# A change to a kernel

A Trainium2 kernel in raw Bass. Each change is traced through the code before it is run; then its result is given, and at the end why.

## The inputs

From the reference program:

~~~python
D_MODEL = 1024
BATCH = 1
SEQ = 1024
DEPTH = 1
ATT_HEADS = 16
ATT_HEAD_DIM = 64
KV_LATENT = 128
IDX_HEADS = 8
IDX_DIM = 64
TOPK_MAX = 256
Q_BLOCK = 128
REL_BUCKETS = 32
REL_MAX_DIST = 128
SSM_INNER = 2 * D_MODEL
SSM_HEAD_DIM = 64
SSM_HEADS = SSM_INNER // SSM_HEAD_DIM
SSM_GROUPS = 4
SSM_HEADS_PER_GROUP = SSM_HEADS // SSM_GROUPS
SSM_STATE = 128
SSM_CONV = 4
SSM_CHUNK = 128
SSM_XBC = SSM_INNER + 2 * SSM_GROUPS * SSM_STATE
FFN_DIM = 2816
FFN_CONV = 3
EPS = 1e-6
IN_SPLITS = (
    ATT_HEADS * ATT_HEAD_DIM,
    KV_LATENT,
    IDX_HEADS * IDX_DIM,
    IDX_DIM,
    IDX_HEADS,
    SSM_INNER,
    SSM_XBC,
    SSM_HEADS,
    D_MODEL,
    D_MODEL,
)
IN_COLS = sum(IN_SPLITS)
MEM_TOKENS = 256
ROPE_THETA = 10000.0
RMS_EPS = 1e-6
NEG_INF = -1e30
MLA_HEADS = 8
Q_LORA = 256
KV_LORA = 128
MLA_NOPE = 64
MLA_ROPE = 32
MLA_QK = MLA_NOPE + MLA_ROPE
MLA_V = 64
MLA_W = MLA_HEADS * MLA_V
DIFF_HEADS = 4
DIFF_D = 32
DIFF_V = 2 * DIFF_D
MEM_HEADS = 4
def setup_inputs(seed=0):
    out = dict(first_inputs(seed))
    for name, value in second_inputs(seed + 1).items():
        if name != "x":
            out[name + "_2"] = value
    return out
def setup_inputs(seed=0):
    import zlib
    import numpy as np
    out = dict(_drawn_inputs(seed))
    spreads = {}
    factors = {'kv_norm': 5.002,
     'conv_ssm_b': 6.474,
     'conv_ffn_b': 7.479,
     'norm_g_2': 8.0,
     'mla_q_norm_g_2': 8.0,
     'mla_kv_norm_g_2': 8.0,
     'mla_qn_g_2': 8.0,
     'mla_kn_g_2': 8.0,
     'diff_qn_g_2': 8.0,
     'diff_kn_g_2': 8.0,
     'diff_lambda_2': 3.97,
     'diff_subln_g_2': 8.0,
     'mem_norm_g_2': 8.0,
     'mem_qn_g_2': 8.0,
     'mem_kn_g_2': 8.0}
    for name, (base, spread) in spreads.items():
        noise = np.random.default_rng([zlib.crc32(name.encode()), seed]).standard_normal(out[name].shape)
        drawn = base * np.exp(spread * noise) if base else spread * noise
        out[name] = __import__('jax').numpy.asarray(drawn.astype(out[name].dtype))
    for name, factor in factors.items():
        out[name] = (out[name] * factor).astype(out[name].dtype)
    return out
~~~

## The kernel

This version passes the check below. Parts that the changes do not touch are left out, as marked.

~~~python
import math
from contextlib import ExitStack
import numpy as np
import concourse.bass as bass
from concourse import mybir
F32 = mybir.dt.float32
BF16 = mybir.dt.bfloat16
I32 = mybir.dt.int32
F32R = mybir.dt.float32r
ALU = mybir.AluOpType
ACT = mybir.ActivationFunctionType
AX = mybir.AxisListType
P = 128
S = 1024
D = 1024
TT = S // P
KT = D // P
EPS = 1e-6
HEADS, HD = 16, 64
LAT = 128
IDXH = 8
TOPK = 256
INNER = 2048
SSMH = 32
GROUPS = 4
HPG = SSMH // GROUPS
CONV = 4
FFN = 2816
FT = FFN // P
XT = (INNER + 2 * GROUPS * 128) // P
O_Q, O_C, O_QI, O_KI, O_WI, O_Z, O_X, O_DT, O_GA, O_GS = (
    0, 1024, 1152, 1664, 1728, 1736, 3784, 6856, 6888, 7912)
BUCKETS, REL_MAX = 32, 128
MEMT = 256
MLAH, NOPE, ROPE, MQK = 8, 64, 32, 96
DH, DD = 8, 32
MEMH = 4
LAM0 = 0.8 - 0.6 * math.exp(-0.3 * 0)
THETA = 10000.0
BIG = 1e30
LOW, TAKEN, SPLIT = -3e38, -3.4e38, -3.2e38
Kf = 1024
W_SLOTS = 8
EXTRA_SLOTS = (12, 13, 14, 15)
def bucket_table():
    n = np.maximum(255 - np.arange(384), 0)
    exact = BUCKETS // 2
    large = exact + (np.log(np.maximum(n, 1).astype(np.float32) / exact)
                     / math.log(REL_MAX / exact) * (BUCKETS - exact)).astype(np.int32)
    b = np.where(n < exact, n, np.minimum(large, BUCKETS - 1))
    out = (b[None, :] == np.arange(BUCKETS)[:, None]).astype(np.float32)
    out[BUCKETS - 1] -= 1.0
    return out
def hybrid_two_blocks(nc, t):
    ctx = ExitStack()
    with ctx:
        def sb(name, shape, dt=F32):
            return ctx.enter_context(nc.sbuf_tensor(name, shape, dt))
        def sem(name):
            return ctx.enter_context(nc.semaphore(name))
        arena_at = -(-nc.sbuf_base // 32) * 32
        arena = sb("arena", [P, 49 * Kf])
        rounded_tiles = {}
        def rounded(off):
            if off not in rounded_tiles:
                rounded_tiles[off] = nc.alloc_sbuf_tensor_at(f"rounded{off}", [P, Kf], F32R,
                                                             offset=arena_at + int(off * Kf) * 4)
            return rounded_tiles[off][:, :]
        def at(off, *shape):
            o, n = int(off * Kf), int(np.prod(shape))
            v = arena[:, o:o + n]
            if len(shape) == 2:
                v = v.rearrange("p (a b) -> p a b", b=shape[1])
            if len(shape) == 3:
                v = v.rearrange("p (a b c) -> p a b c", b=shape[1], c=shape[2])
            return v
# ... lines 77 to 79 left out
        after = scan[:, 1, :]
        ones = scan[:, 2, :]
        strip = sb("strip", [P, S], BF16)
# ... lines 83 to 87 left out
        dt, adt = dtbuf[:, :, 0, :], dtbuf[:, :, 1, :]
        cosb = dtbuf[:, :, 0, 0:16]
        sinb = dtbuf[:, :, 0, 16:32]
        stat = sb("stat", [P, 256])
        neghalf = sb("neghalf", [P, 1])
        negmax = sb("negmax", [P, 4])
        rsum = sb("rsum", [P, 8])
        rinv = sb("rinv", [P, 8])
        lam = sb("lam", [P, 8])
        head_gain = sb("head_gain", [P, 2])
        r_dtb, r_alog, r_dskip = rows[:, 0:32], rows[:, 32:64], rows[:, 64:96]
        r_qn, r_kn = rows[:, 96:192], rows[:, 192:288]
        r_dqn, r_dkn = rows[:, 288:320], rows[:, 320:352]
        sub_gain, head_pair = rows[:, 352:353], rows[:, 354:356]
        r_mqn, r_mkn = rows[:, 416:480], rows[:, 480:544]
        ROWS = [("dt_bias", r_dtb), ("a_log", r_alog), ("d_skip", r_dskip),
                ("mla_qn_g_2", r_qn), ("mla_kn_g_2", r_kn), ("diff_qn_g_2", r_dqn),
                ("diff_kn_g_2", r_dkn), ("mem_qn_g_2", r_mqn),
                ("mem_kn_g_2", r_mkn)]
        COLS = [("conv_ssm_w", 0, 0, CONV * XT), ("conv_ssm_b", 0, 96, XT), ("norm_mix", 0, 120, KT),
# ... lines 108 to 110 left out
        COL_ROWS = [128, 88, 88, 44]
        N_CONSTS = len(COLS) + 4
        def dram(name, shape):
            return nc.dram_tensor(name, shape, F32, kind="Internal").ap()
# ... lines 115 to 121 left out
        psum = ctx.enter_context(nc.psum_tensor("psum", [P, 8, 512], F32))
# ... lines 123 to 127 left out
        tile_of, before = {}, {}
        def bank(name, n=1):
            b = turn[0] if turn[0] + n <= 8 else 0
            turn[0] = (b + n) % 8
            before[name] = owner[b:b + n]
            used[b] += 1
            owner[b:b + n] = [(b, used[b])] * n
            tile_of[name] = (b, used[b], n)
            return psum_of(name)
        def psum_of(name):
            b, _, n = tile_of[name]
            return psum[:, b, :] if n == 1 else psum[:, b:b + n, :].rearrange("p a b -> p (a b)")
        def full(name):
            return filled[tile_of[name][0]]
        def completed(name):
            return filled[tile_of[name][0]], tile_of[name][1]
        def empty(name):
            return evacuated[tile_of[name][0]]
        def written(name):
            return evacuated[tile_of[name][0]], tile_of[name][1] + 1
        def vacated(name, k=0):
            b, count = before[name][k]
            return evacuated[b], count + 1
# ... lines 151 to 157 left out
        def slot_at(i):
            return 41 + i if i < W_SLOTS else EXTRA_SLOTS[i - W_SLOTS]
# ... lines 160 to 174 left out
        def loaded(name):
            i, count = weights[name]
            return wslot_in[i], count
        def weight_at(name, n):
            base = at(slot_at(weights[name][0]), Kf)
            return base[:, 0:(Kf // n) * n].rearrange("p (a b) -> p a b", b=n)
        def split(name):
            return weights_split, split_order.index(name) + 1
        def parts_at(name, n):
            i = weights[name][0]
            return [rounded(slot_at(s))[:, 0:(Kf // n) * n].rearrange("p (a b) -> p a b", b=n) for s in (i + 1, i)]
        def kp(ap):
            return ap.rearrange("(k p) n -> p k n", p=P)
        w_in = kp(t["w_in"][0])
        w_in2 = kp(t["w_in_2"][0])
        def w_cols(name, w, k0, kn, lo, n, gate=0, split=False):
            weight(name, [(kn, n, 0, n, w[:, k0:k0 + kn, lo:lo + n])], gate, split)
        def w_wide(name, w, kn, lo, n, gate=0, split=False):
            for k in range(0, kn, 2):
                w_cols((name, k), w, k, 2, lo, n, gate, split)
# ... lines 195 to 197 left out
        C_N = LAT + IDXH + SSMH
# ... lines 199 to 233 left out
        for c, (lo, n) in enumerate(IN2):
# ... lines 235 to 252 left out
        exp_ready = sem("exp_ready")
        probs_ready = sem("probs_ready")
# ... lines 255 to 283 left out
        x3_out = sem("x3_out")
        pos_in = sem("pos_in")
        dn_spent = sem("dn_spent")
        angle = sem("angle")
        trig = sem("trig")
        w_small_in = sem("w_small_in")
        heads_ready = sem("heads_ready")
        sq_ready = sem("sq_ready")
        sq_made = sem("sq_made")
        out_done = sem("out_done")
        hT = at(0, KT, S)
        x_tok = at(8, TT, D)
        hs = at(16, 2, D)
        qT = at(8, KT, S)
        attT = qT
        zbuf = at(37.5, 4, 512)
        qiT, kiT = at(18, 4, S), at(22, S)
        ckvT = at(24, LAT * TT)
        score_off = {}
# ... lines 303 to 320 left out
        def rings(l_off, p_offs, pt_off):
            return ([at(l_off + n, S) for n in range(2)], [at(q, S) for q in p_offs],
                    [at(pt_off + n, S) for n in range(3)])
# ... lines 324 to 328 left out
        def xbc_at(j):
            return xsT[:, j, :] if j < 16 else bT[:, j - 16, :] if j < 20 else cT[:, j - 20, :]
# ... lines 331 to 357 left out
        memx, memT, memkv, kmT = (at(8, 2, D), at(10, KT, MEMT), at(40, 2, 512),
                                   scan[:, :, :].rearrange("p (a c) b -> p a (c b)", a=2))
# ... lines 360 to 363 left out
        pA, pB, zT = at(8, TT, 416), at(24, TT, 1024), at(32, KT, S)
        trigT = [at(13 + 0.125 * n, TT, 16) for n in range(5)]
        invf, posf, pos_i = at(13.75, 16), at(13.8125, TT), at(13.875, TT).bitcast(I32)
        lamv = at(14, 4, 32)
        dsq = at(14.5, 768)
        vM = at(12, TT, 512)
        qTm, kTm = at(0, MLAH, S), at(16, MLAH, S)
        cqT, ckv2T = at(41, 2, S), at(43, S)
        wuq, wukv = at(44, 2, 768), at(45.5, D)
        qtok, ktok = [at(46.5, 768), at(48, 768)], [at(47.25, 768), at(11.25, 768)]
        htmp = at(48.75, 256)
        probs2 = [at(off, S) for off in (47, 48, 8, 9, 10, 11)]
        pT2 = [at(41, 4, 512), at(43, 8, 512)]
        odT, odsq, rs_wide = at(16, 2, S), at(18, 2, S), at(20, 2, TT, P)
        xo = at(24, TT, D)
        y2hi, y2lo = [[rounded(off + k) for k in range(KT)] for off in (0, 32)]
        stat_col, stat_n, stat_at = {}, {}, {}
        squared_n = {}
        def chain(name, col, width, by_act=False):
            stat_n[name] = len(stat_n) + 1
            stat_at[name] = (col, width)
# ... lines 385 to 416 left out
        def high(name):
            return high_made, part_order.index(name) + 1
        def parts(name):
            return parts_made, part_order.index(name) + 1
        def down_step(c, k):
            return c * (FT - 1) + k + 1
        def stat_of(name, k=None):
            col, width = stat_at[name]
            return stat[:, col:col + width] if k is None else stat[:, col + k:col + k + 1]
        def rooted(name):
            return rstd_ready, stat_n[name]
        def bc(ap, n, axis=2):
            shape = list(ap.shape)
            return ap.unsqueeze(axis).broadcast_to(shape[:axis] + [n] + shape[axis:])
        block = ctx.enter_context(nc.Block())
        def chunks(n):
            return [(lo, min(n, lo + 512)) for lo in range(0, n, 512)]
        def unit(ph, i, nk, q, k, v, **more):
            return dict(ph=ph, i=i, nk=nk, q=q, k=k, v=v, **more)
        units1 = []
        for i in range(TT):
            for h in range(HEADS):
                r, j = 64 * (h % 2), h // 2
                units1.append(unit(
                    "a", i, i + 1, qT[r:r + 64, j, i * P:(i + 1) * P],
                    lambda lo, hi, r=r, j=j: kT[r:r + 64, j, lo:hi],
                    lambda b, h=h: v[:, b, h * 64:h * 64 + 64], h=h,
                    mask=strip[:, (7 - i) * P:S] if i < 2 else negmask[:, score_off[i]:score_off[i] + (i + 1) * P]))
        N1 = len(units1)
        subs2 = []
        for h in range(MLAH):
            for i in range(TT):
                subs2.append(unit(
                    "m", i, i + 1, qTm[0:MQK, h, i * P:(i + 1) * P],
                    lambda lo, hi, h=h: kTm[0:MQK, h, lo:hi],
                    lambda b, h=h: vM[:, b, (h // 2) * P:(h // 2 + 1) * P], h=h, mask=strip[:, (7 - i) * P:S]))
        for h in range(DH // 2):
            for i in range(TT):
                for m in (2 * h, 2 * h + 1):
                    r, j = 32 * (m % 4), m // 4
                    subs2.append(unit(
                        "d", i, i + 1, pB[r:r + 32, i, j * P:(j + 1) * P],
                        lambda lo, hi, r=r, j=j: pB[r:r + 32, lo // P:hi // P, 256 + j * P:256 + (j + 1) * P],
                        lambda b, h=h: pB[:, b, 512 + (h // 2) * P:512 + (h // 2 + 1) * P], h=h, m=m,
                        mask=strip[:, (7 - i) * P:S]))
        for h in range(MEMH):
            for i in range(TT):
                r, j = 64 * (h % 2), h // 2
                subs2.append(unit(
                    "e", i, 2, pB[r:r + 64, i, 768 + j * P:768 + (j + 1) * P],
                    lambda lo, hi, r=r, j=j: kmT[r:r + 64, j, lo:hi],
                    lambda b, h=h: memkv[:, b, 256 + (h // 2) * P:256 + (h // 2 + 1) * P], h=h, mask=strip[:, 0:256]))
        def first_map(u):
            return u["ph"] == "d" and u["m"] % 2 == 0
        def sweep_of(u):
            return "PV", u["ph"], u["h"], u["i"] // 4
        blocks2 = [n for n, u in enumerate(subs2) if not first_map(u)]
        sweeps2 = [n for n in blocks2 if subs2[n]["i"] % 4 == 3]
        T_LAG, PV_LAG = 3, 5
        def probs_slot(n):
            return n % len(probs2)
        def sweep_before(n):
            done = [m for m in sweeps2 if m < n and subs2[m]["i"] // 4 == subs2[n]["i"] // 4]
            return sweep_of(subs2[done[-1]]) if done else None
        turned_at = {n + T_LAG: n for n in blocks2}
        summed_at = {n + PV_LAG: n for n in sweeps2}
        STEPS2 = len(subs2) + PV_LAG + 2
        pair_end = {j: max(n for n in sweeps2 if subs2[n]["ph"] == "d" and subs2[n]["h"] == 2 * j + 1) + PV_LAG + 1
                    for j in range(2)}
        def last_group(u):
            return (u["nk"] - 1) // 4
        def end_phase(eng):
            eng.drain()
            eng.sem_inc(phase_done, 1)
        @block.tensor
        def _(pe):
            def mm(out, lhsT, rhs, start=True, stop=True):
                return pe.matmul(out, lhsT, rhs, start=start, stop=stop)
            def tr(out, src):
                n = src.shape[0]
                return pe.transpose(out, src, ident[0:n, 0:n])
            def four(name, blocks):
                out = bank(name)
                pe.wait_ge(*vacated(name))
                for n, src in enumerate(blocks):
                    last = tr(out[:, n * P:(n + 1) * P], src)
                last.then_inc(full(name), 1)
# ... lines 504 to 529 left out
            def three(out, whigh, wlow, xhigh, xlow, first, last):
                mm(out, whigh, xlow, first, False)
                mm(out, whigh, xhigh, False, False)
                return mm(out, wlow, xhigh, False, last)
# ... lines 534 to 575 left out
            def attend(units, base, after_block):
                n = len(units)
                pending = None
                for s in range(n + 4):
# ... lines 580 to 590 left out
                    if 0 <= s - 2 < n:
                        u, g = units[s - 2], base + s - 2
                        probs = A1[1][g % 3]
                        pe.wait_ge(exp_ready, g + 1)
                        for grp in range(last_group(u) + 1):
                            out = bank(("T", g, grp))
                            pe.wait_ge(*vacated(("T", g, grp)))
                            for b in range(4 * grp, min(4 * grp + 4, u["nk"])):
                                last = tr(out[:, (b - 4 * grp) * P:(b - 4 * grp + 1) * P], probs[:, b * P:(b + 1) * P])
                            last.then_inc(full(("T", g, grp)), 1)
                    if 0 <= s - 3 < n:
                        u, g = units[s - 3], base + s - 3
                        pT = A1[2][g % 3]
                        pe.wait_ge(*written(("T", g, last_group(u))))
                        out = bank(("O", g))
                        pe.wait_ge(*vacated(("O", g)))
# ... lines 607 to 621 left out
            def norm_tiles(key, src, n0, tiles, before=None):
                for tt in tiles:
                    pe.wait_ge(scaled, n0 + tt + 1)
                    for half in range(2):
                        four((key, tt, half), [src[:, tt % 2, (4 * half + n) * P:(4 * half + n + 1) * P] for n in range(4)])
# ... lines 627 to 689 left out
            def att_transposed(i):
                pe.wait_ge(*written(("O", HEADS * i + HEADS - 1)))
                for half in range(2):
                    four(("aT", i, half), [att[:, 0, (4 * half + n) * P:(4 * half + n + 1) * P] for n in range(4)])
# ... lines 694 to 734 left out
            NG = TT * GROUPS
# ... lines 736 to 862 left out
                        last.then_inc(full((key, tt - 1, half)), 1)
            end_phase(pe)
            pe.wait_ge(phase_done, 4 * 9)
            for s in range(STEPS2):
                if s < len(subs2):
                    u, name = subs2[s], ("S", N1 + s)
                    out = bank(name, 1 if u["nk"] <= 4 else 2)
                    pe.wait_ge(*vacated(name))
                    pe.wait_ge(*vacated(name, -1))
                    for lo, hi in chunks(u["nk"] * P):
                        last = mm(out[:, lo:hi], u["q"], u["k"](lo, hi))
                    last.then_inc(full(name), 1)
                if s in turned_at:
                    n = turned_at[s]
                    u = subs2[n]
                    probs = probs2[probs_slot(n)]
                    pe.wait_ge(probs_ready, blocks2.index(n) + 1)
                    for grp in range(last_group(u) + 1):
                        four(("T", N1 + n, grp), [probs[:, b * P:(b + 1) * P] for b in range(4 * grp, min(4 * grp + 4, u["nk"]))])
                if s in summed_at:
                    n = summed_at[s]
                    u, name = subs2[n], sweep_of(subs2[n])
                    first = 4 * (u["i"] // 4)
                    pT = pT2[u["i"] // 4]
                    pe.wait_ge(*written(("T", N1 + n, last_group(u))))
                    out = bank(name)
                    pe.wait_ge(*vacated(name))
                    for b in range(u["nk"]):
                        lo = max(0, b - first) * P if u["ph"] != "e" else 0
                        last = mm(out[:, lo:512], u["v"](b), pT[:, b, lo:512], b == 0, b == u["nk"] - 1)
                    last.then_inc(full(name), 1)
                for j in range(2):
                    if s == pair_end[j] + 2:
                        pe.wait_ge(sub_squared, j + 1)
                        out = bank(("ss", j))
                        pe.wait_ge(*vacated(("ss", j)))
                        for tt in range(TT):
                            last = mm(out[:, 2 * tt:2 * tt + 2], odsq[:, j, tt * P:(tt + 1) * P], head_pair)
                        last.then_inc(full(("ss", j)), 1)
# ... lines 902 to 910 left out
        def _(sp):
            def row_ap(name):
                a = t[name][0] if len(t[name].shape) > 1 else t[name]
                return a.rearrange("(k p) -> k p", p=P) if len(a.shape) == 1 else a.rearrange("j (k p) -> (j k) p", p=P)
# ... lines 915 to 927 left out
            def relative_bias():
                sp.wait_ge(*written("bias"))
                src = bias_row[0:HEADS, :].unsqueeze(1).broadcast_to([HEADS, P, 384])
                sp.dma_start(bias_d, src).then_inc(bias_out, 16)
                sp.wait_ge(bias_out, 16)
                src = bass.AP(bias_d.tensor, P - 1, [[384 - 1, P], [P * 384, HEADS], [1, 256]])
                sp.dma_start(biasT, src).then_inc(bias_in, 16)
            def gate_rows():
                sp.wait_ge(phase_done, 4 * 3)
                for c in range(TT):
                    if c:
                        sp.wait_ge(gated, GROUPS * c)
                    sp.dma_start(zc, z_d[c * P:(c + 1) * P, :]).then_inc(z_in, 16)
            def branch_inputs():
                sp.wait_ge(*completed(("so", 0, KT - 1)))
                sp.dma_start(attTd.rearrange("p k s -> p (k s)"), attT_d).then_inc(back_in[1], 16)
            def tokens_again():
                sp.wait_ge(phase_done, 4 * 1)
                sp.dma_start(hT.rearrange("p k s -> p (k s)"), hT_d).then_inc(back_in[0], 16)
            def residual():
                sp.wait_ge(*completed(("ao", KT - 1)))
                sp.dma_start(x1E, t["x"][0].rearrange("(a p) n -> p a n", p=P)).then_inc(x_again, 16)
            def mla_weights():
                sp.wait_ge(phase_done, 4 * 8)
                sp.dma_start(wuq, kp(t["w_uq_2"][0])).then_inc(w_small_in, 16)
                sp.dma_start(wukv, t["w_ukv_2"][0]).then_inc(w_small_in, 16)
# ... lines 954 to 971 left out
        def _(pool):
            def power(*names):
                for name in names:
                    pool.wait_ge(mean_ready, stat_n[name])
                    v = stat_of(name)
                    pool.tensor_tensor(out=v, in0=v, in1=neghalf[:, 0:1].broadcast_to(list(v.shape)),
                                       op=ALU.pow).then_inc(rstd_ready, 1)
            def split_weights(*names):
                for name in names:
                    n = 416 if name[0] == ("in2", 0) else P
                    raw = weight_at(name, n)
                    high_part, low_part = parts_at(name, n)
                    pool.wait_ge(*loaded(name))
                    pool.tensor_copy(high_part, raw)
                    pool.drain()
                    pool.tensor_tensor(out=low_part, in0=raw, in1=high_part.bitcast(F32),
                                       op=ALU.subtract).then_inc(weights_split, 1)
# ... lines 989 to 1015 left out
            NG = TT * GROUPS
            for n in range(NG + 5):
                c, g = n // GROUPS, n % GROUPS
                if n < NG:
# ... lines 1020 to 1024 left out
                    for part, out in zip(adt_parts, step[n % 2]):
                        ins = pool.tensor_tensor(out=out.rearrange("p (h l) -> p h l", l=P), in0=bc(tri[:, :], HPG, 1),
                                                 in1=bc(part[:, c, HPG * g:HPG * (g + 1)].bitcast(F32), P), op=ALU.mult)
                    ins.then_inc(step_made, 1)
                m = n - 2
                if GROUPS <= m < NG - GROUPS:
# ... lines 1031 to 1094 left out
        def _(act):
            def copy(out, name, src=None, func=ACT.Copy, scale=1.0):
                act.wait_ge(*completed(name))
                src = psum_of(name) if src is None else src
                act.activation(out, src, func, scale=scale).then_inc(empty(name), 1)
            def high_part(out, src):
                return act.activation(out, src, ACT.Copy).then_inc(high_made, 1)
            def square_sum(name, src, junk, k=None):
                act.drain()
                ins = act.activation(junk, src, ACT.Square, accum_out=stat_of(name, k))
                return ins
            def scale_tile(name, key, src, buf, tt, first=False):
                if not first and tt >= 2:
                    act.wait_ge(*completed((key, tt - 2, 1)))
                act.wait_ge(*rooted(name))
                r = stat_of(name)
                act.activation(buf[:, tt % 2, :], src, ACT.Copy, scale=r).then_inc(scaled, 1)
# ... lines 1112 to 1226 left out
            NG = TT * GROUPS
# ... lines 1228 to 1265 left out
            def gate_again(n):
                act.dma_start(gate, gate_d[n // KT, n % KT]).then_inc(gate_in, 16)
# ... lines 1268 to 1330 left out
            for k in range(FT):
# ... lines 1332 to 1337 left out
                if k == 12:
                    act.wait_ge(angle, 1)
                    act.activation(trigT[3], trigT[1], ACT.Sin)
                    act.activation(trigT[4], trigT[1], ACT.Sin, scale=0.5)
                    act.activation(lam[:, 2:4], lam[:, 0:2], ACT.Exp).then_inc(trig, 1)
            copy(kmT.rearrange("p a b -> p (a b)"), ("kmT",))
            act.wait_ge(*completed(("dn", 1, TT - 1)))
# ... lines 1345 to 1404 left out
                    for half in range(2):
                        name = (key, tt - 1, half)
                        copy(dst[0:MQK, 4 * half:4 * half + 4, (tt - 1) * P:tt * P], name,
                             psum_of(name)[0:MQK, :].rearrange("p (a b) -> p a b", b=P), scale=head_gain[0:MQK, n:n + 1])
            end_phase(act)
            act.wait_ge(phase_done, 4 * 9)
            for s in range(STEPS2):
                if s < len(subs2):
                    u, g = subs2[s], N1 + s
                    act.wait_ge(*written(("S", g)))
                    p = probs2[probs_slot(s)][:, 0:u["nk"] * P]
                    act.activation(p, p, ACT.Exp, scale=-1.0, bias=negmax[:, s % 4:s % 4 + 1],
                                   accum_out=rsum[:, s % 8:s % 8 + 1]).then_inc(exp_ready, 1)
                if s in turned_at:
                    n = turned_at[s]
                    u = subs2[n]
                    pT = pT2[u["i"] // 4]
                    if u["i"] % 4 == 0 and sweep_before(n) is not None:
                        act.wait_ge(*completed(sweep_before(n)))
                    here = slice((u["i"] % 4) * P, (u["i"] % 4 + 1) * P)
                    for grp in range(last_group(u) + 1):
                        name = ("T", N1 + n, grp)
                        m = min(4, u["nk"] - 4 * grp)
                        copy(pT[:, 4 * grp:4 * grp + m, here], name,
                             psum_of(name)[:, 0:m * P].rearrange("p (a b) -> p a b", b=P))
                for j in range(2):
                    if s == pair_end[j] + 1:
                        act.wait_ge(*written(("PV", "d", 2 * j + 1, 1)))
                        act.activation(odsq[:, j, :], odT[:, j, :], ACT.Square).then_inc(sub_squared, 1)
            end_phase(act)
            act.wait_ge(phase_done, 4 * 10)
            act.dma_start(xo.rearrange("p a n -> p (a n)"), x3_d).then_inc(back_in[3], 16)
# ... lines 1437 to 1439 left out
        def _(dve):
            def tt_(out, a, b, op):
                return dve.tensor_tensor(out=out, in0=a, in1=b, op=op)
            def stt(out, a, scalar, b, op0, op1):
                return dve.scalar_tensor_tensor(out=out, in0=a, scalar=scalar, in1=b, op0=op0, op1=op1)
            def mean(name, n):
                v = stat_of(name)
                dve.tensor_scalar(v, v, 1.0 / n, EPS, ALU.mult, ALU.add).then_inc(mean_ready, 1)
            def heads(ap, n):
                return ap.rearrange("p (h c) -> p h c", h=n)
            def with_gain(key, dst, m, col, tiles):
                for tt in tiles:
                    for half in range(2):
                        dve.wait_ge(*completed((key, tt, half)))
                        src = psum_of((key, tt, half)).rearrange("p (a b) -> p a b", b=P)
                        g = cols[:, m, col + 4 * half:col + 4 * half + 4]
                        tt_(dst[:, 4 * half:4 * half + 4, tt * P:(tt + 1) * P], src, bc(g, P), ALU.mult).then_inc(empty((key, tt, half)), 1)
            def low_part(name, out, src, high_part):
                dve.wait_ge(*high(name))
                return tt_(out, src, high_part.bitcast(F32), ALU.subtract).then_inc(parts_made, 1)
# ... lines 1460 to 1463 left out
            for m, r in enumerate(COL_ROWS):
                ins = dve.tensor_copy(cols[:, m, 0:r], src[:, m * P:m * P + r])
            ins.then_inc(empty("cols"), 1)
            dve.wait_ge(*completed("bias"))
            dve.tensor_copy(bias_row[0:HEADS, :], psum_of("bias")[0:HEADS, 0:384]).then_inc(empty("bias"), 1)
            dve.drain()
            for n in range(TT):
# ... lines 1471 to 1481 left out
            dve.wait_ge(*rooted("ckv"))
            tt_(c_lat, c_lat, bc(stat_of("ckv"), LAT), ALU.mult).then_inc(heads_ready, 1)
            n = 0
            for i in range(2, TT):
                nk = (i + 1) * P
                sc = scores[:, score_off[i]:score_off[i] + nk]
                for h in range(IDXH):
                    dve.wait_ge(*written(("ix", i, h)))
                    w = craw[:, i, LAT + h:LAT + h + 1]
                    if h == 0:
                        dve.tensor_scalar(sc, rel[:, n % 2, 0:nk], w, None, ALU.mult).then_inc(relu_used, 1)
                    else:
                        stt(sc, rel[:, n % 2, 0:nk], w, sc, ALU.mult, ALU.add).then_inc(relu_used, 1)
                    dve.drain()
                    n += 1
# ... lines 1497 to 1509 left out
            for i, sc in enumerate(score_rows, 2):
                dve.tensor_scalar(negmask[:, score_off[i]:score_off[i] + (i + 1) * P], sc, SPLIT, BIG, ALU.is_gt, ALU.mult)
            dve.wait_ge(rows_in, 16 * len(ROWS))
            f0, f1, f2, f3 = dtmp
            tt_(dt, craw[:, :, LAT + IDXH:LAT + IDXH + SSMH], bc(r_dtb, TT, 1), ALU.add)
# ... lines 1515 to 1543 left out
            for tt in range(TT):
                for half in range(2):
                    dve.wait_ge(*completed(("v", tt, half)))
                    dve.tensor_copy(v[:, tt, half * 512:half * 512 + 512], psum_of(("v", tt, half))).then_inc(empty(("v", tt, half)), 1)
            dve.wait_ge(bias_in, 16)
            def attend(units, base):
                n = len(units)
                for s in range(n + 3):
                    if s < n:
# ... lines 1553 to 1559 left out
                        if g >= 2:
                            dve.wait_ge(exp_ready, g - 1)
                        dve.tensor_tensor_reduce(
                            out=A1[0][g % 2][:, 0:w], in0=out[:, 0:w], in1=u["mask"], scale=1.0, scalar=3e38,
                            op0=ALU.add, op1=ALU.min, accum_out=negmax[:, g % 4:g % 4 + 1]).then_inc(empty(("S", g)), 1)
                    if s >= 3:
                        u, g = units[s - 3], base + s - 3
# ... lines 1567 to 1595 left out
            NG = TT * GROUPS
# ... lines 1597 to 1610 left out
            def ssd_mix(n):
                c, g = n // GROUPS, n % GROUPS
                dve.wait_ge(*written(("sg", c, g)))
                m = heads(mix[n % 2], HPG)
                tail = m[:, :, P - 1:P].broadcast_to([P, HPG, 64])
                if c < TT - 1:
                    if n >= 2:
                        dve.wait_ge(*completed(("st", (n - 2) // GROUPS, (n - 2) % GROUPS)))
                    tt_(heads(xds[n % 2], HPG), heads(xdt[c % 2][:, g * 512:(g + 1) * 512], HPG), tail, ALU.mult)
                    dve.drain()
                tt_(m, m, bc(cbm[c % 2][:, g * P:(g + 1) * P], HPG, 1), ALU.mult).then_inc(mixed, 1)
# ... lines 1622 to 1681 left out
            def add_to(x, key, c, tt):
                part = x[:, tt, c * 512:(c + 1) * 512]
                dve.wait_ge(*completed((key, c, tt)))
                tt_(part, part, psum_of((key, c, tt)), ALU.add).then_inc(empty((key, c, tt)), 1)
# ... lines 1686 to 1700 left out
            def gate_times_value(j):
                dve.wait_ge(silu_made, j + 1)
                tt_(actT[:, j, :], actT[:, j, :], accF[j % 2], ALU.mult)
# ... lines 1704 to 1823 left out
            tt_(pA[:, :, 0:256], pA[:, :, 0:256], bc(cc[:, 0:TT], 256), ALU.mult)
            tt_(pA[:, :, 256:384], pA[:, :, 256:384], bc(cc[:, TT:2 * TT], 128), ALU.mult).then_inc(heads_ready, 1)
            def rotate(x, tt, n, tmp):
                c = cosb[:, tt, :].unsqueeze(1).unsqueeze(1).broadcast_to([P, n, 2, 16])
                s = sinb[:, tt, :].unsqueeze(1).unsqueeze(1).broadcast_to([P, n, 2, 16])
                tm = tmp[:, 0:n * 32].rearrange("p (h a c) -> p h a c", a=2, c=16)
                tt_(tm, x, s, ALU.mult)
                tt_(x, x, c, ALU.mult)
                dve.drain()
                tt_(x[:, :, 0, :], x[:, :, 0, :], tm[:, :, 1, :], ALU.subtract)
                return tt_(x[:, :, 1, :], x[:, :, 1, :], tm[:, :, 0, :], ALU.add)
# ... lines 1835 to 1867 left out
            for tt in range(TT):
                q = heads(pB[:, tt, 768:1024], 4)
                ins = tt_(q, q, bc(r_mqn, 4, 1), ALU.mult)
            ins.then_inc(heads_ready, 1)
            dve.drain()
            end_phase(dve)
            def head_squares(tt):
                for n, (key, name, w) in enumerate((("mq", ("uq", tt), MQK), ("mk", ("ukv", tt), 128))):
                    squares = psum_of(name)[:, 0:MLAH * w].rearrange("p (h c) -> p h c", c=w)[:, :, 0:MQK]
                    dve.wait_ge(sq_made, 2 * tt + n + 1)
                    dve.reduce_sum(stat_of((key, tt)), squares, axis=AX.X).then_inc(empty(name), 1)
                    dve.drain()
                    mean((key, tt), MQK)
            head_squares(0)
            for tt in range(TT):
                sides = (("mq", qtok[tt % 2], r_qn), ("mk", ktok[tt % 2], r_kn))
                for key, x, gain in sides:
# ... lines 1885 to 1889 left out
                    dve.drain()
                    rotate(xh[:, :, 64:96].rearrange("p h (a c) -> p h a c", a=2), tt, MLAH, htmp).then_inc(heads_ready, 1)
                    dve.drain()
                if tt < TT - 1:
                    head_squares(tt + 1)
            end_phase(dve)
            dve.wait_ge(phase_done, 4 * 9)
            for s in range(STEPS2):
                if s < len(subs2):
                    u, name = subs2[s], ("S", N1 + s)
                    w = u["nk"] * P
                    dve.wait_ge(*completed(name))
                    held = s - len(probs2)
                    if held >= 0 and not first_map(subs2[held]):
                        dve.wait_ge(*completed(("T", N1 + held, last_group(subs2[held]))))
                    dve.tensor_tensor_reduce(
                        out=probs2[probs_slot(s)][:, 0:w], in0=psum_of(name)[:, 0:w], in1=u["mask"], scale=1.0, scalar=3e38,
                        op0=ALU.add, op1=ALU.min, accum_out=negmax[:, s % 4:s % 4 + 1]).then_inc(empty(name), 1)
                n = s - 2
                if n in blocks2:
                    u = subs2[n]
                    w = u["nk"] * P
                    p = probs2[probs_slot(n)][:, 0:w]
                    r = rinv[:, n % 8:n % 8 + 1]
                    dve.wait_ge(exp_ready, N1 + n + 1)
                    if u["ph"] != "d":
                        dve.reciprocal(r, rsum[:, n % 8:n % 8 + 1])
                        dve.drain()
                        dve.tensor_scalar(p, p, r, None, ALU.mult).then_inc(probs_ready, 1)
                    else:
                        p0, r0 = probs2[probs_slot(n - 1)][:, 0:w], rinv[:, n % 8 - 1:n % 8]
# ... lines 1921 to 1923 left out
                        dve.drain()
                        stt(p, p0, r0, p, ALU.mult, ALU.add).then_inc(probs_ready, 1)
                if s - 1 in summed_at:
                    u = subs2[summed_at[s - 1]]
# ... lines 1928 to 1932 left out
                    if u["ph"] == "d":
                        dve.tensor_copy(odT[half, h // 2, here], o).then_inc(empty(name), 1)
                    else:
                        z = zT[half, h // 2 + (6 if u["ph"] == "e" else 0), here]
                        tt_(z, o, z, ALU.mult).then_inc(empty(name), 1)
                for j in range(2):
                    sums = stat_of(("sub", j))
                    if s == pair_end[j] + 3:
                        dve.wait_ge(*completed(("ss", j)))
                        dve.tensor_copy(sums, psum_of(("ss", j))[:, 0:2 * TT]).then_inc(empty(("ss", j)), 1)
                        dve.drain()
                        mean(("sub", j), 64)
                    if s == pair_end[j] + 6:
                        dve.wait_ge(*rooted(("sub", j)))
                        dve.tensor_copy(rs_wide[:, j, :, :].rearrange("p a (h c) -> p (a h) c", c=64),
                                        bc(sums, 64)).then_inc(sub_spread, 1)
                    if s == pair_end[j] + 9:
                        for half in range(2):
                            name, here = ("sr", j, half), slice(512 * half, 512 * half + 512)
                            dve.wait_ge(*completed(name))
                            stt(odT[:, j, here], psum_of(name), sub_gain, odT[:, j, here],
                                ALU.mult, ALU.mult).then_inc(empty(name), 1)
                            dve.drain()
                            tt_(zT[:, 4 + j, here], zT[:, 4 + j, here], odT[:, j, here], ALU.mult)
# ... lines 1957 to 1964 left out
_INS = ["x", "rel_bias", "norm_mix", "w_in", "kv_norm", "w_uk", "w_uv", "conv_ssm_w", "conv_ssm_b", "dt_bias",
# ... lines 1966 to 1969 left out
def kernel(**inputs):
    import concourse.bacc as bacc
    from concourse.bass_utils import run_bass_kernel_spmd
    nc = bacc.Bacc("TRN2", target_bir_lowering=False, num_devices=1)
    arrays = {name: np.ascontiguousarray(inputs[name]) for name in _INS}
    arrays["buckets"] = bucket_table()
    t = {name: nc.dram_tensor(f"in_{name}", a.shape, mybir.dt.from_np(a.dtype), kind="ExternalInput").ap()
         for name, a in arrays.items()}
    t["out"] = nc.dram_tensor("out_0", (1, S, D), F32, kind="ExternalOutput").ap()
    hybrid_two_blocks(nc, t)
    r = run_bass_kernel_spmd(nc, [{f"in_{name}": a for name, a in arrays.items()}], core_ids=[0])
    return r.results[0]["out_0"]
~~~

## The check

Each version is built for the chip and then run in the instruction-level simulator with its race detector on. The run must end, and the outputs must be finite and agree with the reference within bounds. A version can fail by a data race, a semaphore race, a deadlock, NaN or inf, wrong values, a read of memory that it has not written, or a refusal by the build. The simulator fills memory that was never written with NaN and refuses most reads of bytes that still belong to an earlier tile. The race detector takes semaphore waits and drains, with what follows from them, as order. Queue order serves between TensorE's matmuls and transposes, except in the row-tile case below; on another engine it does not order a compute instruction's write after an earlier compute instruction's read, whatever the distance. It also counts as data races, when nothing orders them, two engines on one PSUM bank and 32-partition quadrant, reads included; two matmuls from different row tiles of one tiling mode into one bank and quadrant; and two Pool instructions in which different Q7 cores both read or both write the same 16 partitions, the cores being counted from each operand's start partition. A wait on an engine's compute instruction covers its earlier compute instructions. Most reads of SBUF or PSUM bytes last written under another tensor's name are refused, padding included.

## Change 1, to the kernel above

~~~diff
--- before.py
+++ after.py
@@ -94,6 +94,7 @@
         rsum = sb("rsum", [P, 8])
         rinv = sb("rinv", [P, 8])
         lam = sb("lam", [P, 8])
+        negmax4, rsum4, rinv4 = [[stat[:, 98 + 12 * m + 4 * n:102 + 12 * m + 4 * n] for n in range(3)] for m in range(3)]
         head_gain = sb("head_gain", [P, 2])
         r_dtb, r_alog, r_dskip = rows[:, 0:32], rows[:, 32:64], rows[:, 64:96]
         r_qn, r_kn = rows[:, 96:192], rows[:, 192:288]
@@ -290,6 +291,7 @@
         heads_ready = sem("heads_ready")
         sq_ready = sem("sq_ready")
         sq_made = sem("sq_made")
+        maximum4 = sem("maximum4")
         out_done = sem("out_done")
         hT = at(0, KT, S)
         x_tok = at(8, TT, D)
@@ -372,7 +374,7 @@
         wuq, wukv = at(44, 2, 768), at(45.5, D)
         qtok, ktok = [at(46.5, 768), at(48, 768)], [at(47.25, 768), at(11.25, 768)]
         htmp = at(48.75, 256)
-        probs2 = [at(off, S) for off in (47, 48, 8, 9, 10, 11)]
+        probs2 = [at(off, S) for off in (47, 48, 8, 9, 10, 11, 40)]
         pT2 = [at(41, 4, 512), at(43, 8, 512)]
         odT, odsq, rs_wide = at(16, 2, S), at(18, 2, S), at(20, 2, TT, P)
         xo = at(24, TT, D)
@@ -460,19 +462,20 @@
                         lambda b, h=h: pB[:, b, 512 + (h // 2) * P:512 + (h // 2 + 1) * P], h=h, m=m,
                         mask=strip[:, (7 - i) * P:S]))
         for h in range(MEMH):
-            for i in range(TT):
+            for i in (3, 7):
                 r, j = 64 * (h % 2), h // 2
                 subs2.append(unit(
-                    "e", i, 2, pB[r:r + 64, i, 768 + j * P:768 + (j + 1) * P],
-                    lambda lo, hi, r=r, j=j: kmT[r:r + 64, j, lo:hi],
-                    lambda b, h=h: memkv[:, b, 256 + (h // 2) * P:256 + (h // 2 + 1) * P], h=h, mask=strip[:, 0:256]))
+                    "e", i, 2 * 4, [pB[r:r + 64, i - 3 + n, 768 + j * P:768 + (j + 1) * P] for n in range(4)],
+                    kmT[r:r + 64, j, :],
+                    lambda b, h=h: memkv[:, b, 256 + (h // 2) * P:256 + (h // 2 + 1) * P], h=h, four=len(subs2) % 3))
         def first_map(u):
             return u["ph"] == "d" and u["m"] % 2 == 0
         def sweep_of(u):
             return "PV", u["ph"], u["h"], u["i"] // 4
         blocks2 = [n for n, u in enumerate(subs2) if not first_map(u)]
+        subs4 = [n for n, u in enumerate(subs2) if u["ph"] == "e"]
         sweeps2 = [n for n in blocks2 if subs2[n]["i"] % 4 == 3]
-        T_LAG, PV_LAG = 3, 5
+        T_LAG, PV_LAG = 5, 7
         def probs_slot(n):
             return n % len(probs2)
         def sweep_before(n):
@@ -869,8 +872,12 @@
                     out = bank(name, 1 if u["nk"] <= 4 else 2)
                     pe.wait_ge(*vacated(name))
                     pe.wait_ge(*vacated(name, -1))
-                    for lo, hi in chunks(u["nk"] * P):
-                        last = mm(out[:, lo:hi], u["q"], u["k"](lo, hi))
+                    if u["ph"] == "e":
+                        for n, q in enumerate(u["q"]):
+                            last = mm(out[:, n * MEMT:(n + 1) * MEMT], q, u["k"])
+                    else:
+                        for lo, hi in chunks(u["nk"] * P):
+                            last = mm(out[:, lo:hi], u["q"], u["k"](lo, hi))
                     last.then_inc(full(name), 1)
                 if s in turned_at:
                     n = turned_at[s]
@@ -878,7 +885,8 @@
                     probs = probs2[probs_slot(n)]
                     pe.wait_ge(probs_ready, blocks2.index(n) + 1)
                     for grp in range(last_group(u) + 1):
-                        four(("T", N1 + n, grp), [probs[:, b * P:(b + 1) * P] for b in range(4 * grp, min(4 * grp + 4, u["nk"]))])
+                        spots = [2 * m + grp for m in range(4)] if u["ph"] == "e" else range(4 * grp, min(4 * grp + 4, u["nk"]))
+                        four(("T", N1 + n, grp), [probs[:, b * P:(b + 1) * P] for b in spots])
                 if s in summed_at:
                     n = summed_at[s]
                     u, name = subs2[n], sweep_of(subs2[n])
@@ -887,9 +895,10 @@
                     pe.wait_ge(*written(("T", N1 + n, last_group(u))))
                     out = bank(name)
                     pe.wait_ge(*vacated(name))
-                    for b in range(u["nk"]):
+                    keys = 2 if u["ph"] == "e" else u["nk"]
+                    for b in range(keys):
                         lo = max(0, b - first) * P if u["ph"] != "e" else 0
-                        last = mm(out[:, lo:512], u["v"](b), pT[:, b, lo:512], b == 0, b == u["nk"] - 1)
+                        last = mm(out[:, lo:512], u["v"](b), pT[:, b, lo:512], b == 0, b == keys - 1)
                     last.then_inc(full(name), 1)
                 for j in range(2):
                     if s == pair_end[j] + 2:
@@ -1411,19 +1420,35 @@
             for s in range(STEPS2):
                 if s < len(subs2):
                     u, g = subs2[s], N1 + s
-                    act.wait_ge(*written(("S", g)))
                     p = probs2[probs_slot(s)][:, 0:u["nk"] * P]
-                    act.activation(p, p, ACT.Exp, scale=-1.0, bias=negmax[:, s % 4:s % 4 + 1],
-                                   accum_out=rsum[:, s % 8:s % 8 + 1]).then_inc(exp_ready, 1)
+                    if u["ph"] == "e":
+                        act.wait_ge(maximum4, subs4.index(s) + 1)
+                        held = s - len(probs2)
+                        if not first_map(subs2[held]):
+                            act.wait_ge(*completed(("T", N1 + held, last_group(subs2[held]))))
+                        for n in range(4):
+                            ins = act.activation(p[:, n * MEMT:(n + 1) * MEMT], psum_of(("S", g))[:, n * MEMT:(n + 1) * MEMT],
+                                                 ACT.Exp, scale=-1.0, bias=negmax4[u["four"]][:, n:n + 1],
+                                                 accum_out=rsum4[u["four"]][:, n:n + 1])
+                        act.drain()
+                        act.sem_inc(empty(("S", g)), 1)
+                        act.sem_inc(exp_ready, 1)
+                    else:
+                        act.wait_ge(*written(("S", g)))
+                        act.activation(p, p, ACT.Exp, scale=-1.0, bias=negmax[:, s % 4:s % 4 + 1],
+                                       accum_out=rsum[:, s % 8:s % 8 + 1]).then_inc(exp_ready, 1)
                 if s in turned_at:
                     n = turned_at[s]
                     u = subs2[n]
                     pT = pT2[u["i"] // 4]
-                    if u["i"] % 4 == 0 and sweep_before(n) is not None:
+                    if (u["i"] % 4 == 0 or u["ph"] == "e") and sweep_before(n) is not None:
                         act.wait_ge(*completed(sweep_before(n)))
                     here = slice((u["i"] % 4) * P, (u["i"] % 4 + 1) * P)
                     for grp in range(last_group(u) + 1):
                         name = ("T", N1 + n, grp)
+                        if u["ph"] == "e":
+                            copy(pT[:, grp, :], name)
+                            continue
                         m = min(4, u["nk"] - 4 * grp)
                         copy(pT[:, 4 * grp:4 * grp + m, here], name,
                              psum_of(name)[:, 0:m * P].rearrange("p (a b) -> p a b", b=P))
@@ -1900,13 +1925,24 @@
                     w = u["nk"] * P
                     dve.wait_ge(*completed(name))
                     held = s - len(probs2)
-                    if held >= 0 and not first_map(subs2[held]):
-                        dve.wait_ge(*completed(("T", N1 + held, last_group(subs2[held]))))
-                    dve.tensor_tensor_reduce(
-                        out=probs2[probs_slot(s)][:, 0:w], in0=psum_of(name)[:, 0:w], in1=u["mask"], scale=1.0, scalar=3e38,
-                        op0=ALU.add, op1=ALU.min, accum_out=negmax[:, s % 4:s % 4 + 1]).then_inc(empty(name), 1)
+                    if u["ph"] == "e":
+                        dve.tensor_reduce(negmax4[u["four"]], psum_of(name).rearrange("p (a b) -> p a b", b=MEMT),
+                                          axis=AX.X, op=ALU.min).then_inc(maximum4, 1)
+                    else:
+                        if held >= 0 and not first_map(subs2[held]):
+                            dve.wait_ge(*completed(("T", N1 + held, last_group(subs2[held]))))
+                        dve.tensor_tensor_reduce(
+                            out=probs2[probs_slot(s)][:, 0:w], in0=psum_of(name)[:, 0:w], in1=u["mask"], scale=1.0, scalar=3e38,
+                            op0=ALU.add, op1=ALU.min, accum_out=negmax[:, s % 4:s % 4 + 1]).then_inc(empty(name), 1)
                 n = s - 2
-                if n in blocks2:
+                if n in blocks2 and subs2[n]["ph"] == "e":
+                    p = probs2[probs_slot(n)].rearrange("p (a b) -> p a b", b=MEMT)
+                    r4 = rinv4[subs2[n]["four"]]
+                    dve.wait_ge(exp_ready, N1 + n + 1)
+                    dve.reciprocal(r4, rsum4[subs2[n]["four"]])
+                    dve.drain()
+                    tt_(p, p, bc(r4, MEMT), ALU.mult).then_inc(probs_ready, 1)
+                elif n in blocks2:
                     u = subs2[n]
                     w = u["nk"] * P
                     p = probs2[probs_slot(n)][:, 0:w]
~~~

### Trace

1. The hunks, in order:
   - `negmax4, rsum4, rinv4`: nine 4-column views, `stat` columns 98 to 133.
   - New semaphore `maximum4`.
   - `probs2` gains a seventh slot, `at(40, S)`.
   - The "e" units become 4 heads times `i in (3, 7)`, each with four query blocks, nk 8 and a `four` index. `subs4` is added. `T_LAG, PV_LAG` becomes 5, 7.
   - PE: four 256-column score matmuls, reordered transposes, two key blocks in PV.
   - ACT: for "e", exp directly from PSUM, then drain and two `sem_inc`; pT copies of full width.
   - DVE: `tensor_reduce` with min, a four-wide reciprocal and one broadcast multiply.

2. Unit numbers. "m" gives 8*8 = 64 units (0..63), "d" gives 2*8*4 = 64 (64..127), and "e" gives 8 (128..135). `len(subs2)` is 136 and STEPS2 = 136+7+2 = 145, so s runs 0..144. `pair_end[1]` = 127+7+1 = 135, and its last event, +9 = 144, still falls inside. `pair_end[0]` = 95+8 = 103. These counts close.

3. Score matmuls of "e". Each query is [64, 128] and kmT[r:r+64, j, :] is [64, 256]. Outputs are at columns 0, 256, 512 and 768, two per 2 KiB bank, and none crosses a bank. Does the second start in a bank harm the first? The Trainium skill's page on PSUM says `first_mm` clears bits and not data; neither group accumulates later. All four use the same row range, so no two row tiles meet within the unit. Closed.

4. Layout of transposes. Probability block 2m+g is query block m, key block g. `spots` for grp 0 is 0,2,4,6 and for grp 1 is 1,3,5,7. `copy(pT[:, grp, :], name)` puts key block grp over four query blocks. PV sums b = 0 and 1 over lo = 0..511. `last_group` with nk 8 is 1, so two T banks match. For i = 3 and 7 the sweep is i//4 = 0 and 1, and the 512-token output agrees. `sweep_before` is waited for by the added `u["ph"] == "e"` condition, which protects pT. Closed.

5. Statistics. At s = 131 the reduce writes negmax4[131 % 3], the view used by unit 128. DVE at step 130 waited for `exp_ready` of N1+128+1, so exp 128 has finished reading it. ACT writes rsum4 for 131 after `maximum4` 4, and that reduce follows the reciprocal of 128 (DVE step 130), covered as an earlier DVE instruction. rinv4 is reused after a multiply whose `probs_ready` PE takes before step 133's transposes. Unit 131's reciprocal is at DVE step 133, after the wait for exp 131. Does this order it after multiply 128? DVE step 131 waits on held T(124), and `completed` S(133) covers PE only to step 132. Exp 131 waits for reduce 131, which follows multiply 128 (DVE step 130) on DVE. Closed. The use of stat columns 98..133 by other chains lies in left-out lines and is not judged.

6. Ring of seven with lag 5. For s in "m", slot s%7 held unit s-7, whose transposes PE issues at step s-2. DVE waits for its T completion. When the held unit is a first map, its reader is the DVE combination for s-6, and PE waits for that `probs_ready` at step s-1 before S(s), whose completion DVE awaits. In "e", ACT waits for `maximum4`, which carries that order, or for T(held). Closed for ring reuse.

7. PSUM reads by ACT after DVE. DVE reduces the two S banks, increments `maximum4`, then ACT reads and releases the banks after a drain. One release per tenure is kept: DVE no longer increments `empty` for "e". The drain precedes both `sem_inc`, so `exp_ready` counts completed work. Closed.

8. Who owns floats 40K..41K of the arena? Neighbours: zT = at(32, KT, S) ends at 40K, and pT2[0] starts at 41K. Between them `memkv` = `at(40, 2, 512)` is 1024 floats, exactly 40K..41K. The "e" value operand is `memkv[:, b, 256 + (h // 2) * P:...]`, still read after the change. Slot 6 therefore lies wholly on `memkv`, live memory values included. Its writes come at s = 6, 13, ..., 125 in "m" and "d", so memory values are gone before the first "e" PV. No printed line reloads memkv after phase 9.

9. Is there also a race around this? Unit 132 has slot 132 % 7 = 6. ACT writes the slot at its step 132, and DVE rewrites it with `tt_(p, p, bc(r4, MEMT), ALU.mult)` at DVE step 134. PE reads memkv columns 256..383 of both halves in PV of unit 128 at PE step 135.
   - Does DVE wait for that PV? Before the multiply it waits for S(134) (PE step 134) and `exp_ready` of unit 132. Both precede PV 128 in program order. No.
   - Does PE wait for the multiply? At step 135 it waits for `probs_ready` of unit 130 (DVE step 132), written T(128) (ACT step 133) and bank vacancies. Counting back from PV(128): T(130) two banks, S(135) two, PV(127) one, T(129) two, S(134) two. The previous tenant of PV(128)'s bank is S(134) at the latest. Its release follows exp 134, which waits for reduce 134, and that reduce stands before multiply 132 in DVE step 134. PV(127)'s release, after the multiply, is not needed at this distance.
   
   So nothing orders the DVE write and the PE read.

10. The ACT exp write of unit 132 is ordered before PV(128) through T(128), copied at ACT step 133. The DVE multiply remains the unordered party. PV(129) at step 136 takes `probs_ready` only to unit 131, another candidate.

11. Weighing. The overlap at 40K gives wrong memory values on every schedule, and also an unordered write against a matmul read, which the race detector meets during the run, before outputs are compared. The earlier overwrites are ordered and alone would give only wrong values. The forecast is a data race on the memkv bytes, with wrong values as the second possibility.

Verdict before the run: it fails with a data race (chance of passing: 4 in 100).

### Result

The version failed with a data race.

~~~text
RaceCondition: Single-core race (core 0)
READ(arena) without proper synchronization with prior op WRITE(arena) which is DVE instruction #2738, but this READ is only synchronized with DVE instructions through #2736.
Prior Instruction I-25808 : DVE TensorTensor out=[dt.float32@arena_set+40960:[[50176, 128], [1, 1024]]] in=[dt.float32@arena_set+40960:[[50176, 128], [1, 1024]], dt.float32@stat_set+122:[[256, 128], [1, 4], [0, 256]]] op=AluOpType.mult  update:S[probs_ready]++1
Current Instruction I-15503 :  PE Matmult wait:S[evacuated4]>=211 out=[dt.float32@psum_set+2560:[[4096, 128], [1, 512]]] in=[dt.float32@arena_set+41984:[[50176, 128], [1, 512]], dt.float32@arena_set+41216:[[50176, 128], [1, 128]]] start_tensor_calc=True stop_tensor_calc=False tile_size=(128, 128) tile_position=(0, 0) 
~~~

## Trying a fix

Steps 8 and 9 found it: DVE #2738 writes arena+40960 with `rinv4` column 122, unit 132's multiply in slot 6. The PE read at arena+41216 is `memkv`. The arena is full around it, so slot 6 must go; six slots suffice under lag 5.

~~~diff
--- before.py
+++ after.py
@@ -375,5 +375,5 @@
         qtok, ktok = [at(46.5, 768), at(48, 768)], [at(47.25, 768), at(11.25, 768)]
         htmp = at(48.75, 256)
-        probs2 = [at(off, S) for off in (47, 48, 8, 9, 10, 11, 40)]
+        probs2 = [at(off, S) for off in (47, 48, 8, 9, 10, 11)]
         pT2 = [at(41, 4, 512), at(43, 8, 512)]
         odT, odsq, rs_wide = at(16, 2, S), at(18, 2, S), at(20, 2, TT, P)
~~~

No slot touches `memkv` any more. Reuse now follows transposes at PE step s-1, which precede S(s), awaited by DVE and, through `maximum4`, by ACT. A first map's last DVE read, at step s-3, is followed by the drain in step s-1 before its slot is rewritten. No new wait crosses the existing order, so a deadlock is unlikely. What remains open is the use of stat columns 98 to 133 by left-out chains, and hidden wrong values. Chance of passing: 84 in 100.

The patched version passed the check.

The pass bears out that the overlap was the fault and that six slots suffice in the check; the patched version was not run on a chip. The patch cures the fault. It gives up only the seventh slot: DVE already waits for S(s), which PE issues after the transposes of step s-1, so the smaller ring adds no order. The four-block "e" units and both lags stay.

## Why change 1 failed

The rule comes from the check: accesses by two engines to the same bytes, one of them a write, need a wait. Before the change no slot of `probs2` lay on `memkv`, so the probabilities and the memory values needed no order between them.

A chip would be harmed too (not run): by the code, slot 6 overwrites the memory values from unit 6 on, before any "e" PV.

The trace in hindsight. The forecast was right. Steps 8 and 9 decided it, and step 9's count back to S(134) fits `evacuated4`.

Step 5 is false in "DVE step 131 waits on held T(124)": for "e" units the held wait is on ACT, and unit 124 is a first map, for which ACT skips it too. Its closure still holds through exp 131 and reduce 131.

Step 10 is false in "another candidate": PV(129) follows T(131) in banks 6 and 7, so it takes bank 0, last held by PV(127). DVE releases that at step 135, after multiply 132 at step 134, so the pair is ordered.

Step 5 left other uses of `stat` columns 98 to 133 open because lines are left out. The patched version keeps those columns and passes, so the check finds no harmful clash there.

To carry over. When a ring of scratch slots grows into a hand-placed arena, compute the new slot's exact range and check it against every view that is written or read while the ring is in use, and every view whose contents are read later. Where the slot takes bytes whose old contents are no longer needed, check that the first new write is ordered after the last read or write of those contents.
